# A change to a kernel

A Trainium2 kernel in Tile. Each change is traced through the code before it is run; then its result is given, and at the end why.

## The inputs

From the reference program:

~~~python
D_MODEL = 1024
BATCH = 1
SEQ = 256
DEPTH = 2
CHUNK = 64
N_MIXERS = 2
N_SSD_LAYERS = (DEPTH + 1) // 2
N_ATTN_LAYERS = DEPTH // 2
EPS = 1e-6
SSD_EXPAND = 2
SSD_D_INNER = SSD_EXPAND * D_MODEL
SSD_HEAD_DIM = 64
SSD_HEADS = SSD_D_INNER // SSD_HEAD_DIM
SSD_GROUPS = 4
SSD_HEADS_PER_GROUP = SSD_HEADS // SSD_GROUPS
SSD_STATE = 128
SSD_CONV = 4
SSD_CONV_CH = SSD_D_INNER + 2 * SSD_GROUPS * SSD_STATE
SSD_IN = SSD_D_INNER + SSD_CONV_CH + SSD_HEADS
ATTN_HEADS = 8
ATTN_HEAD_DIM = D_MODEL // ATTN_HEADS // 2
ATTN_V_DIM = 2 * ATTN_HEAD_DIM
ATTN_IN = 3 * D_MODEL
ROPE_THETA = 500000.0
ROPE_DIM = ATTN_HEAD_DIM // 4
Q_BLOCK = 128
D_FF = 2816
FFN_CONV = 3
N_A = DEPTH // 2
N_B = DEPTH - N_A
MEM_LEN = 256
MEM_HEADS = 4
MEM_HEAD_DIM = D_MODEL // 8
MEM_WIDTH = MEM_HEADS * MEM_HEAD_DIM
CONV_DIM = D_MODEL
CONV_WIDTH = 3
FOX_HEADS = 8
FOX_HEAD_DIM = D_MODEL // FOX_HEADS
FOX_WIDTH = FOX_HEADS * FOX_HEAD_DIM
D_FF_2 = ((8 * D_MODEL // 3 + 255) // 256) * 256
def setup_inputs(seed=0):
    out = dict(first_inputs(seed))
    for name, value in second_inputs(seed + 1).items():
        if name != "x":
            out[name + "_2"] = value
    return out
def setup_inputs(seed=0):
    import zlib
    import numpy as np
    out = dict(_drawn_inputs(seed))
    spreads = {}
    factors = {'ssd_conv_b': 2.775,
     'attn_q_norm_g': 2.885,
     'attn_k_norm_g': 2.957,
     'attn_lk1': 3.189,
     'attn_lk2': 5.004,
     'attn_subln_g': 3.048,
     'ffn_conv_b': 3.653,
     'ffn_norm_2': 4.304,
     'mix_norm_2': 2.909,
     'mem_norm_2': 8.0,
     'kv_norm_2': 8.0,
     'final_norm_2': 2.731}
    for name, (base, spread) in spreads.items():
        noise = np.random.default_rng([zlib.crc32(name.encode()), seed]).standard_normal(out[name].shape)
        drawn = base * np.exp(spread * noise) if base else spread * noise
        out[name] = __import__('jax').numpy.asarray(drawn.astype(out[name].dtype))
    for name, factor in factors.items():
        out[name] = (out[name] * factor).astype(out[name].dtype)
    return out
~~~

## The kernel

This version passes the check below. Parts that the changes do not touch are left out, as marked.

~~~python
import math
from contextlib import ExitStack
import numpy as np
import concourse.bass as bass
import concourse.tile as tile
from concourse import mybir
from concourse.masks import make_identity
F32 = mybir.dt.float32
F32R = mybir.dt.float32r
BF16 = mybir.dt.bfloat16
I32 = mybir.dt.int32
AF = mybir.ActivationFunctionType
ALU = mybir.AluOpType
AX = mybir.AxisListType
S = 256
D = 1024
KD = 8
KF = 22
NEG = -1e30
LINE = 64
LAMBDA_INIT = 0.8 - 0.6 * math.exp(-0.3)
INV_FREQ = (1.0, 0.1939227432012558, 0.03760603070259094, 0.007292664609849453,
# ... lines 23 to 27 left out
ROUND = 12582912.0
PI_IN = 3.1415925
COLS = (
    ("nm0", 8), ("nm1", 8), ("nf0", 8), ("nf1", 8), ("ssdn", 16),
    ("f00", 8), ("f01", 8), ("f10", 8), ("f11", 8), ("mx0", 8), ("mx1", 8),
    ("memn", 8), ("kvn", 8), ("fin", 8),
    ("cw0", 24), ("cw1", 24), ("cw2", 24), ("cw3", 24), ("cb", 24),
    ("qg2", 1), ("kg2", 1), ("dtb", 1), ("alog", 1), ("bf", 1), ("subln", 1),
    ("ac0", 8), ("ac1", 8), ("ac2", 8),
# ... lines 37 to 39 left out
COL = {}
NCOL = 0
# ... lines 42 to 44 left out
ROWS = (("dskip", 32), ("qg", 64), ("kg", 64), ("lq1", 64), ("lk1", 64), ("lq2", 64),
        ("lk2", 64), ("invf", 8))
ROW = {}
NROW = 0
# ... lines 49 to 52 left out
    def __init__(self, mv, i):
        self.mv, self.i = mv, i
    def __getitem__(self, at):
        _, k, *rest = at
        if isinstance(k, slice):
            ap = self.mv.span(k.start, k.stop)[:, :, self.i]
        else:
            ap = self.mv[k][:, self.i]
        return ap[:, rest[0]] if rest else ap
class Moving:
    def __init__(self, net, pool, n, tag, base, near):
        self.off = []
        o = 0
        for k in range(n):
            o += ((LINE if k in near else 3 * LINE) - base - o * 4) % 256 // 4
            self.off.append(o)
            o += 2 * S
        self.flat = net.t(pool, [128, o], F32R, tag)
    def __getitem__(self, k):
        o = self.off[k]
        return self.flat[:, o:o + 2 * S].rearrange("p (t s) -> p t s", t=2)
    def span(self, a, b):
        o = self.off[a]
        assert self.off[b - 1] == o + (b - 1 - a) * 2 * S
        return self.flat[:, o:o + (b - a) * 2 * S].rearrange("p (k t s) -> p k t s", t=2, s=S)
    def parts(self):
        return Part(self, 0), Part(self, 1)
class Net:
    def __init__(self, ctx, tc, I, out):
# ... lines 82 to 85 left out
        pool = lambda name, bufs, **k: ctx.enter_context(tc.tile_pool(name=name, bufs=bufs, **k))
# ... lines 87 to 130 left out
        self.rv = self.t(c, [128, NROW], F32, "rv")
        nc.sync.dma_start(out=self.rv, in_=I["rv"].to_broadcast([128, NROW]))
        self.ident = self.t(c, [128, 128], F32, "ident")
        make_identity(nc, self.ident)
# ... lines 135 to 137 left out
        for p in (0, 32):
            nc.vector.tensor_copy(out=self.sel[p:p + 32], in_=self.ident[p:p + 32, p:p + 32])
        self.ones = self.t(c, [128, 128], F32, "ones")
        nc.vector.memset(self.ones, 1.0)
        self.onesr = self.t(c, [128, 128], F32R, "onesr")
        nc.vector.tensor_copy(out=self.onesr, in_=self.ones)
    def spawn(self, gen, delay=0.0, limit=99):
        self.waiting.append((gen, delay, limit))
        self.admit()
    def admit(self):
        while self.waiting and len(self.active) < self.waiting[0][2]:
            gen, delay, _ = self.waiting.pop(0)
            self.uid += 1
            self.active.append([self.now + delay, gen, self.uid])
    def resume(self):
        self.active.sort(key=lambda a: (a[0], a[2]))
        a = self.active[0]
        d = next(a[1], None)
        if d is None:
            self.active.remove(a)
            self.admit()
        else:
            a[0] = max(self.now, a[0]) + d
    def adv(self, us):
        self.now += us
        while self.active and min(a[0] for a in self.active) <= self.now:
            self.resume()
    def drain(self):
        while self.active:
            self.now = max(self.now, min(a[0] for a in self.active))
            self.resume()
    def col(self, name, j=0, n=1, p=128):
        o = COL[name] + j
        return self.cv[0:p, o:o + n]
    def row(self, name):
        o, n = ROW[name]
        return self.rv[:, o:o + n]
    def t(self, pool, shape, dt=F32, tag=None):
        self.uid += 1
        name = f"{tag}_{self.uid}"
        n = math.prod(shape[1:])
        per = LINE // (2 if dt == BF16 else 4)
        if n % per == 0:
            return pool.tile(shape, dt, tag=tag, name=name)
        flat = pool.tile([shape[0], -(-n // per) * per], dt, tag=tag, name=name)[:, :n]
        if len(shape) == 2:
            return flat
        dims = "abcd"[:len(shape) - 1]
        return flat.rearrange(f"p ({' '.join(dims)}) -> p {' '.join(dims)}",
                              **dict(zip(dims, shape[1:])))
    def psum(self, pool, tag):
        return self.t(pool, [128, 512], F32, tag)
    def load(self, src, n):
        raw = self.t(self.wr, [128, 2048], F32, "wr")
        self.nc.sync.dma_start(out=raw[:, :n], in_=src)
        return raw
    def load_tiles(self, src, j, nt):
        raw = self.t(self.wr, [128, 2048], F32, "wr")
        self.nc.sync.dma_start(
            out=raw[:, :nt * 1024].rearrange("p (t c) -> p t c", t=nt),
            in_=src[j:j + nt].rearrange("t p c -> p t c"))
        return raw
    def split(self, raw, c0, n):
        nc = self.nc
        hi = self.t(self.wh, [128, 1024], F32R, "wh")
        lo = self.t(self.wh, [128, 1024], F32R, "wl")
        nc.scalar.activation(out=hi[:, :n], in_=raw[:, c0:c0 + n], func=AF.Copy)
        self.cnt += 1
        pool = self.share and self.cnt % self.share == 0 and (self.norm is None or self.norm.done)
        eng = nc.gpsimd if pool else nc.vector
        eng.tensor_tensor(out=lo[:, :n], in0=raw[:, c0:c0 + n],
                          in1=hi[:, :n].bitcast(F32), op=ALU.subtract)
        return hi, lo
    def mm3(self, ps, wh, wl, xh, xl, first, last):
        mm = self.nc.tensor.matmul
        mm(ps, lhsT=wh, rhs=xh, start=first, stop=False)
        mm(ps, lhsT=wh, rhs=xl, start=False, stop=False)
        mm(ps, lhsT=wl, rhs=xh, start=False, stop=last)
    def tile_T(self, ps, hi, lo, c0, nk, xh, xl, k0=0, KT=KD):
        for k in range(nk):
            c = c0 + k * 128
            self.mm3(ps, hi[:, c:c + 128], lo[:, c:c + 128], xh[:, k0 + k], xl[:, k0 + k],
                     k0 + k == 0, k0 + k == KT - 1)
            self.adv(0.325)
    def tile_out(self, ps, hi, lo, nk, yy, k0, KT, rot):
        for i in range(nk):
            k = (i + rot) % nk
            w = slice(k * 128, k * 128 + 128)
            y = yy[k0 + k]
            self.mm3(ps[:, :S], hi[:, w], lo[:, w], y[:, 0], y[:, 1], k0 + i == 0,
                     k0 + i == KT - 1)
            self.adv(0.325)
    def evac(self, fn):
        self.deferred.append(fn)
        if len(self.deferred) > self.hold and self.norm is not None:
            self.norm.force()
        if self.norm is None or self.norm.done:
            self.flush()
    def flush(self):
        if self.norm is not None:
            self.norm.force()
        fns, self.deferred = self.deferred, []
        for fn in fns:
            fn()
    def lin_T(self, src, j0, ntiles, evac, xh, xl, raw=None, late=False):
        for j in range(0, ntiles, 2):
            nt = min(2, ntiles - j)
            raw = self.load_tiles(src, j0 + j, nt) if raw is None else raw
            if late and j == 0 and nt == 2:
# ... lines 247 to 279 left out
        def ev():
            for b in range(2):
                evac(b, ps[b])
        self.evac(ev)
    def lin_out(self, src, pieces, yy, scale, after, early=0, ready=None,
                rot=0):
        KT = sum(pieces)
        ps = {}
        def part(m, i):
            if i == 0:
                ps[m] = self.psum(self.psA, "psA")
            k0, n = sum(pieces[:i]), pieces[i]
            raw = self.load(src[m][:, k0 * 128:(k0 + n) * 128], n * 128)
            cut = [n] if n <= 8 else [n - n // 2, n // 2]
            q = 0
            for c in cut:
                hi, lo = self.split(raw, q * 128, c * 128)
                self.tile_out(ps[m], hi, lo, c, yy, k0 + q, KT, rot if i else 0)
                q += c
        while ready is not None and len(ready) < pieces[0]:
            self.now = max(self.now, min(a[0] for a in self.active))
            self.resume()
        for m in range(early):
# ... lines 303 to 311 left out
    def make_norm(self, gname, split=True, sq="act", pool=None, base=64):
        return Norm(self, gname, split, sq, self.xp if pool is None else pool, base)
    def square(self, out, x, eng):
        if eng == "act":
            self.nc.scalar.activation(out=out, in_=x, func=AF.Square)
        else:
            e = self.nc.gpsimd if eng == "pool" else self.nc.vector
            e.tensor_tensor(out=out, in0=x, in1=x, op=ALU.mult)
    def rsqrt(self, v, n, pool=None):
        r = self.t(self.sm if pool is None else pool, [128, 8], F32,
                   "rs" if pool is None else "rsk")
        self.nc.gpsimd.tensor_tensor(out=r[:, :n], in0=v, in1=self.mhalf[:, :n], op=ALU.pow)
        return r
    def mulR(self, out, ps, R, nt=2, scale=None):
        parts = [(out, ps, nt)] if not isinstance(ps, list) else [
            (out[:, i:i + 1], p, 1) for i, p in enumerate(ps)]
        for o, p, n in parts:
            p = p[:, :n * S].rearrange("p (t s) -> p t s", t=n)
            if scale is None:
                self.nc.vector.tensor_tensor(out=o, in0=p, in1=self.bc(R, n), op=ALU.mult)
            else:
                self.nc.vector.scalar_tensor_tensor(out=o, in0=p, scalar=scale,
                                                    in1=self.bc(R, n), op0=ALU.mult, op1=ALU.mult)
    def bc(self, ap, n):
        return ap.unsqueeze(1).to_broadcast([128, n, ap.shape[-1]])
class Norm:
    def __init__(self, net, gname, split, sq, pool, base):
        self.n, self.g, self.split = net, gname, split
        self.done = False
        self.sq = sq
        self.keep = None
        self.wait = 5.0
        self.acc = net.t(net.s2, [128, S], F32, "nacc")
        if split:
            self.xh, self.xl = Moving(net, pool, KD, "xx", base, (0,)).parts()
    def step(self, k, x=None):
        n, nc = self.n, self.n.nc
        x = self.n.X[:, k] if x is None else x
        if self.split:
            self.scale(k, x)
        self.add(k, x)
    def add(self, k, x):
# ... lines 354 to 357 left out
        else:
            sq = n.t(n.sm, [128, S], F32, "sq")
            n.square(sq, x, self.sq if self.split or k < KD - 1 else "dve")
            if self.split or k < KD - 1:
                eng = nc.gpsimd if k < KD - 1 else nc.vector
                eng.tensor_tensor(out=self.acc, in0=self.acc, in1=sq, op=ALU.add)
            else:
# ... lines 365 to 367 left out
    def scale(self, k, x):
        n, nc = self.n, self.n.nc
        g = n.col(self.g, k)
        nc.scalar.activation(out=self.xh[:, k], in_=x, func=AF.Copy, scale=g)
        nc.vector.scalar_tensor_tensor(out=self.xl[:, k], in0=x, scalar=g,
                                       in1=self.xh[:, k].bitcast(F32),
                                       op0=ALU.mult, op1=ALU.subtract)
    def chain(self):
        n, nc = self.n, self.n.nc
        ps = n.psum(n.psM, "psM")
        for b in range(2):
            for i, p in enumerate(self.parts):
                nc.tensor.matmul(ps[:, b:b + 1], lhsT=p[:, b * 128:b * 128 + 128],
                                 rhs=n.ones[:, 0:1], start=i == 0,
                                 stop=i == len(self.parts) - 1)
        n.now += 0.85
# ... lines 384 to 387 left out
        if self.split:
# ... lines 389 to 391 left out
            nc.vector.tensor_tensor(out=rl[:, 0:2], in0=self.rN[:, 0:2],
                                    in1=rh[:, 0:2].bitcast(F32), op=ALU.subtract)
            parts = [(n.t(n.s2, [128, S], F32R, "dg"), r, n.onesr)
                     for r in (rh.bitcast(F32), rl)]
        else:
            parts = [(n.t(n.s2, [128, S], F32, "dg"), self.rN, n.ones)]
        for b in range(2):
            c = slice(b * 128, b * 128 + 128)
# ... lines 400 to 407 left out
        ps = n.psum(n.psM, "psM")
        for i, (dg, _, ones) in enumerate(parts):
            nc.tensor.matmul(ps[:, :S], lhsT=ones, rhs=dg, start=i == 0,
                             stop=i == len(parts) - 1)
        n.now += 0.22
# ... lines 413 to 419 left out
    def force(self):
        while not self.done:
            self.n.now = max(self.n.now, min(a[0] for a in self.n.active))
            self.n.resume()
def first_norm(net, gname):
    nm = net.make_norm(gname)
    for k in range(KD):
        nm.scale(k, net.X[:, k])
    def squares():
        for k in range(KD):
            nm.add(k, net.X[:, k])
            if k % 2:
                yield 1
    nm.wait = 5.5
    net.spawn(squares(), 3)
    return nm
def next_norm(net, gname, split=True, pool=None, base=64):
    box = {}
    def after(m):
        if m == 0:
            box["n"] = net.make_norm(gname, split=split, pool=pool, base=base)
        box["n"].step(m)
    return box, after
def ffn(net, nm, up, down, scale, conv, after, base=64):
    nc, tc = net.nc, net.tc
    net.norm = nm
    with ExitStack() as cx:
        gp = cx.enter_context(tc.tile_pool(name="ffg", bufs=1))
        tp = cx.enter_context(tc.tile_pool(name="fft", bufs=2))
        gg = Moving(net, gp, KF, "gg", base, (0, 11))
        gh, gl = gg.parts()
        if conv is not None:
            pads = [net.t(gp, [128, 2, S + 2], F32, f"pad{i}") for i in range(2)]
            for p in pads:
                nc.gpsimd.memset(p[:, :, 0:2], 0.0)
        held = []
        def product(j, s, t, behind):
            p = net.t(tp, [128, S], F32, "p")
            nc.gpsimd.tensor_tensor(out=p, in0=s, in1=t[:, 1], op=ALU.mult)
            with tc.issue_after(behind.ins) if behind is not None else ExitStack():
                nc.scalar.activation(out=gh[:, j], in_=p, func=AF.Copy)
            nc.gpsimd.tensor_tensor(out=gl[:, j], in0=p, in1=gh[:, j].bitcast(F32),
                                    op=ALU.subtract)
        def ev(j, nt, ps):
            j //= 2
            last = None
            if conv is None:
                t = net.t(tp, [128, 2, S], F32, "t")
                net.mulR(t, ps, nm.R)
            else:
                pd = pads[j % 2]
                net.mulR(pd[:, :, 2:], ps, nm.R)
                t = net.t(tp, [128, 2, S], F32, "t")
                for h in range(2):
                    c = j + 22 * h
                    last = nc.scalar.activation(out=t[:, h], in_=pd[:, h, 2:],
                                                func=AF.Identity,
                                                scale=net.col(f"fw{conv}2", c),
                                                bias=net.col(f"fb{conv}", c))
                    for tap in (1, 0):
                        nc.vector.scalar_tensor_tensor(
                            out=t[:, h], in0=pd[:, h, tap:tap + S],
                            scalar=net.col(f"fw{conv}{tap}", c), in1=t[:, h],
                            op0=ALU.mult, op1=ALU.add)
            s = net.t(tp, [128, S], F32, "s")
            nc.scalar.activation(out=s, in_=t[:, 0], func=AF.Silu)
            if conv is None:
                product(j, s, t, None)
                return
            for job in held:
                product(*job, last)
            held[:] = [(j, s, t)]
        net.lin_T(up, 0, 2 * KF, ev, nm.xh, nm.xl, late=True)
        net.flush()
        for job in held:
            product(*job, None)
        net.norm = None
        net.lin_out(down, (11, 11), gg, scale, after, early=0 if conv is None else 2)
class MemKV:
    def __init__(self, net, cx, layer, mkT, mvN, keep, base):
        self.net, self.layer, self.mkT, self.mvN, self.keep = net, layer, mkT, mvN, keep
        self.pool = cx.enter_context(net.tc.tile_pool(name="memp", bufs=1))
        self.base, self.got_v = base, False
    def prep(self):
        net = self.net
        self.nm = nm = net.make_norm("memn", pool=self.pool, base=self.base)
        if self.layer == 0:
            nm.keep = self.keep
            net.memn = nm
        else:
            nm.R, nm.rN, nm.done = net.memn.R, net.memn.rN, True
        def steps():
            mx = net.load(net.I["memT"].rearrange("p k s -> p (k s)"), KD * S)
            for k in range(KD):
                x = mx[:, k * S:k * S + S]
                if self.layer == 0:
                    nm.step(k, x)
                else:
                    nm.scale(k, x)
                yield 0.4
            self.ready = True
        self.ready = False
        net.spawn(steps(), 1)
    def swap(self):
        net = self.net
        net.flush()
        while not self.ready:
            net.now = max(net.now, min(a[0] for a in net.active))
            net.resume()
        net.norm, self.nm2 = self.nm, net.norm
    def back(self):
        self.net.flush()
        self.net.norm = self.nm2
    def keys(self):
        net, nm = self.net, self.nm
        def ev(j, nt, ps):
            net.mulR(self.mkT[:, j:j + nt], ps, nm.R, nt)
        self.swap()
        net.lin_T(net.I["w_mk"][self.layer], 0, 4, ev, nm.xh, nm.xl)
        self.back()
    def values(self):
        net, nm = self.net, self.nm
        def ev(b, ps):
            net.nc.scalar.activation(out=self.mvN[:, b], in_=ps, func=AF.Copy,
                                     scale=nm.rN[:, b:b + 1])
        self.swap()
        net.lin_N(net.I["w_mv"][self.layer], ev, nm.xh, nm.xl)
        self.back()
        self.got_v = True
def softplus_neg_abs(net, pool, x, out, extra=None):
    nc = net.nc
    ab, e, u, z, l = pool
    nc.vector.scalar_tensor_tensor(out=ab, in0=x, scalar=-1.0, in1=x, op0=ALU.mult, op1=ALU.max)
    if extra is None:
        nc.scalar.activation(out=e, in_=ab, func=AF.Exp, scale=-1.0)
    else:
        abx, ex, col = extra
        nc.vector.tensor_scalar(out=abx[:, S:S + 1], in0=col, scalar1=-1.0, scalar2=None,
                                op0=ALU.mult)
        nc.scalar.activation(out=ex, in_=abx, func=AF.Exp, scale=-1.0)
    nc.vector.tensor_scalar(out=u, in0=e, scalar1=1.0, scalar2=None, op0=ALU.add)
    nc.scalar.activation(out=l, in_=u, func=AF.Ln)
    yield 2
    nc.vector.tensor_scalar(out=u, in0=u, scalar1=-1.0, scalar2=None, op0=ALU.add)
    nc.vector.tensor_scalar(out=z, in0=u, scalar1=0.0, scalar2=None, op0=ALU.is_equal)
    nc.vector.tensor_tensor(out=u, in0=u, in1=z, op=ALU.add)
    nc.vector.tensor_tensor(out=l, in0=l, in1=z, op=ALU.add)
    nc.vector.tensor_tensor(out=l, in0=l, in1=e, op=ALU.mult)
    nc.vector.reciprocal(out=u, in_=u)
    nc.vector.tensor_tensor(out=out, in0=l, in1=u, op=ALU.mult)
    yield 2.0
def ssd(net, nm, after):
    nc, tc, I = net.nc, net.tc, net.I
    net.norm = nm
    net.hold = 2
    net.share = 4
    with ExitStack() as cx:
        P = lambda name, bufs: cx.enter_context(tc.tile_pool(name=name, bufs=bufs))
        yp, p1, p2, p3, p4 = (P(f"ss{i}", max(i, 1)) for i in range(5))
        yy = Moving(net, yp, 16, "yy", 192, (0, 8))
        yh, yl = yy.parts()
        pads = [net.t(yp, [128, 2, S + 3], F32, f"pad{i}") for i in range(2)]
        m3 = net.t(yp, [128, 3, 128], F32, "m3")
        ones32 = net.t(yp, [32, 128], F32, "ones32")
        rows = net.t(yp, [128, S], F32, "rows")
        NT = net.t(yp, [128, 2, 128], F32, "NT")
        cc2 = net.t(yp, [64, S], F32R, "cc2")
        got = {"dt": False}
        made = []
        def dt_chain(ps):
            sp = [net.t(p1, [128, 2, 512], F32, tag) for tag in ("xn", "xdt")]
            sp = [q[:32, b, i * S:i * S + S] for q in sp for b in range(2) for i in range(2)]
            x, l = sp[5], sp[6]
            abx = net.t(p1, [128, 512], F32, "xw")[:32, :S + 1]
            ex = net.t(p1, [128, 3, 128], F32, "cbm")[:32].rearrange("p a b -> p (a b)")[:, :S + 1]
            nc.gpsimd.memset(ones32, 1.0)
            nc.gpsimd.memset(rows[64:96, 128:256], 0.0)
            nc.vector.tensor_tensor(out=x, in0=ps[:32, :S], in1=nm.R[:32], op=ALU.mult)
            nc.vector.tensor_scalar(out=x, in0=x, scalar1=net.col("dtb", p=32), scalar2=None,
                                    op0=ALU.add)
            yield from softplus_neg_abs(net, [abx[:, :S], ex[:, :S]] + sp[2:5], x, l,
                                        (abx, ex, net.col("alog", p=32)))
            nc.vector.scalar_tensor_tensor(out=x, in0=x, scalar=0.0, in1=l,
                                           op0=ALU.max, op1=ALU.add)
            nc.vector.tensor_scalar(out=l, in0=x, scalar1=ex[:, S:S + 1], scalar2=-1.0,
                                    op0=ALU.mult, op1=ALU.mult)
            for b in range(2):
                c = slice(b * 128, b * 128 + 128)
                nc.vector.tensor_tensor_scan(out=rows[0:32, c], data0=ones32, data1=l[:, c],
                                             initial=0.0, op0=ALU.mult, op1=ALU.add)
            nc.vector.tensor_copy(out=rows[32:64], in_=x)
            nc.scalar.activation(out=rows[96:128], in_=rows[0:32], func=AF.Exp)
            dec = sp[7][:, :128]
            nc.scalar.activation(out=dec, in_=rows[0:32, 0:128], func=AF.Exp, scale=-1.0,
                                 bias=rows[0:32, 127:128])
            nc.vector.tensor_tensor(out=rows[64:96, 0:128], in0=dec, in1=x[:, 0:128], op=ALU.mult)
            nc.vector.tensor_copy(out=cc2[0:32], in_=rows[0:32])
            nc.vector.tensor_tensor(out=cc2[32:64], in0=rows[0:32], in1=cc2[0:32].bitcast(F32),
                                    op=ALU.subtract)
            nc.gpsimd.memset(m3, 1.0)
            for i in (0, 2):
                nc.gpsimd.affine_select(out=m3[:, i], in_=m3[:, i], compare_op=ALU.is_ge,
                                        fill=0.0, base=0, pattern=[[1, 128]],
                                        channel_multiplier=-1)
            yield 14
            pt = net.psum(net.psM, "psM")
            for b in range(2):
                c = slice(b * 128, b * 128 + 128)
                nc.tensor.transpose(pt[:, c], rows[:, c], net.ident)
            nc.vector.tensor_copy(out=NT.rearrange("p b c -> p (b c)"), in_=pt[:, :S])
            got["dt"] = True
        def ev_dt(j, nt, ps):
            for p in pads:
                nc.gpsimd.memset(p[:, :, 0:3], 0.0)
            net.spawn(dt_chain(ps),0)
        net.lin_T(I["w_ssd"], 0, 1, ev_dt, nm.xh, nm.xl, raw=net.first)
        v8 = lambda a: a.rearrange("p (h e) -> p h e", h=8)
        bcol = lambda a: a.unsqueeze(2).to_broadcast([128, 8, 64])
        def group(g, BT, CT, xT, y):
            while not got["dt"] or (g and g - 1 not in got):
                yield 1.0
            pc = net.psum(net.psM, "psM")
            nc.tensor.matmul(pc[:, 0:256], lhsT=BT[:, 0:128], rhs=CT, start=True, stop=True)
            nc.tensor.matmul(pc[:, 256:384], lhsT=BT[:, 128:256], rhs=CT[:, 128:256],
                             start=True, stop=True)
            cb = net.t(p1, [128, 3, 128], F32, "cbm")
            nc.vector.tensor_tensor(out=cb, in0=pc[:, :384].rearrange("p (i t) -> p i t", i=3),
                                    in1=m3, op=ALU.mult)
            xn = net.t(p1, [128, 2, 512], F32, "xn")
            for b in range(2):
                pt = net.psum(net.psM, "psM")
                for i in range(4):
                    nc.tensor.transpose(pt[:, i * 128:i * 128 + 128],
                                        xT[:, i, b * 128:b * 128 + 128], net.ident)
                nc.scalar.activation(out=xn[:, b], in_=pt, func=AF.Copy)
            net.now += 0.5
            xdt = net.t(p1, [128, 2, 512], F32, "xdt")
            xw = net.t(p1, [128, 512], F32, "xw")
            for b in range(2):
                nc.vector.tensor_tensor(out=v8(xdt[:, b]), in0=v8(xn[:, b]),
                                        in1=bcol(NT[:, b, 32 + 8 * g:40 + 8 * g]), op=ALU.mult)
            nc.gpsimd.tensor_tensor(out=v8(xw), in0=v8(xn[:, 0]),
                                    in1=bcol(NT[:, 0, 64 + 8 * g:72 + 8 * g]), op=ALU.mult)
            def seg(hp):
                pe = net.psum(net.psM, "psM")
                for u in range(2):
                    h = 8 * g + 2 * hp + u
                    sel = net.sel[:, h:h + 1].to_broadcast([64, 128])
                    nc.tensor.matmul(pe[:, u * 256:u * 256 + 256], lhsT=sel, rhs=cc2,
                                     start=True, stop=True)
                net.now += 0.22
                E = net.t(p4, [128, 2, 2, 128], F32, "E")
                for u in range(2):
                    h = 8 * g + 2 * hp + u
                    for b in range(2):
                        nc.vector.tensor_scalar(
                            out=E[:, u, b], in0=pe[:, u * 256 + b * 128:u * 256 + b * 128 + 128],
                            scalar1=NT[:, b, h:h + 1], scalar2=0.0,
                            op0=ALU.subtract, op1=ALU.min)
                Ef = E.rearrange("p u b t -> p (u b t)")
                nc.scalar.activation(out=Ef, in_=Ef, func=AF.Exp)
                nc.gpsimd.tensor_tensor(
                    out=E, in0=E,
                    in1=cb[:, 0:3:2].unsqueeze(1).to_broadcast([128, 2, 2, 128]), op=ALU.mult)
                return E
            Es = [seg(0), seg(1)]
            yield 1
            Es.append(seg(2))
            yield 1.0
            Es.append(seg(3))
            yield 4
            yp2 = [net.psum(net.psY, "psY") for _ in range(2)]
            for hp in range(4):
                E = Es[hp]
                for u in range(2):
                    c = slice((2 * hp + u) * 64, (2 * hp + u) * 64 + 64)
                    for b in range(2):
                        nc.tensor.matmul(yp2[b][:, c], lhsT=E[:, u, b], rhs=xdt[:, b, c],
                                         start=True, stop=True)
                net.now += 0.85
                if hp == 1:
                    for b in range(2):
                        nc.gpsimd.tensor_tensor(
                            out=v8(xn[:, b]), in0=v8(xn[:, b]),
                            in1=bcol(net.row("dskip")[:, 8 * g:8 * g + 8]), op=ALU.mult)
                if hp == 2:
                    po = net.psum(net.psM, "psM")
                    nc.tensor.matmul(po, lhsT=cb[:, 1], rhs=xw, start=True, stop=True)
                    net.now += 0.86
                    tmp = net.t(p1, [128, 512], F32, "xw")
                    nc.vector.tensor_tensor(out=v8(tmp), in0=v8(po),
                                            in1=bcol(NT[:, 1, 96 + 8 * g:104 + 8 * g]),
                                            op=ALU.mult)
                    nc.gpsimd.tensor_tensor(out=xn[:, 1], in0=xn[:, 1], in1=tmp, op=ALU.add)
                yield 1.6
            for b in range(2):
                nc.vector.tensor_tensor(out=y[:, b], in0=yp2[b], in1=xn[:, b], op=ALU.add)
            got[g] = True
        def gate(g, y, zs):
            while g not in got:
                yield 1.0
            ss = net.t(net.sm, [128, 8], F32, "ss")
            for b in range(2):
                nc.gpsimd.tensor_tensor(out=y[:, b], in0=y[:, b], in1=zs[:, b], op=ALU.mult)
                nc.scalar.activation(out=zs[:, b], in_=y[:, b], func=AF.Square,
                                     accum_out=ss[:, b:b + 1])
            vv = net.t(net.sm, [128, 8], F32, "nv")
            nc.vector.tensor_scalar(out=vv[:, 0:2], in0=ss[:, 0:2], scalar1=1.0 / 512,
                                    scalar2=1e-6, op0=ALU.mult, op1=ALU.add)
            rg = net.rsqrt(vv[:, 0:2], 2)
            for b in range(2):
                nc.vector.tensor_scalar(out=y[:, b], in0=y[:, b], scalar1=rg[:, b:b + 1],
                                        scalar2=None, op0=ALU.mult)
            yield 10
            for i2 in range(2):
                pt = net.psum(net.psM, "psM")
                for i in range(2):
                    for b in range(2):
                        ci = i2 * 2 + i
                        nc.tensor.transpose(pt[:, i * 256 + b * 128:i * 256 + b * 128 + 128],
                                            y[:, b, ci * 128:ci * 128 + 128], net.ident)
                for i in range(2):
                    k = 4 * g + i2 * 2 + i
                    made.append(k)
                    src = pt[:, i * 256:i * 256 + 256]
                    gcol = net.col("ssdn", k)
                    nc.scalar.activation(out=yh[:, k], in_=src, func=AF.Copy, scale=gcol)
                    nc.vector.scalar_tensor_tensor(out=yl[:, k], in0=src, scalar=gcol,
                                                   in1=yh[:, k].bitcast(F32),
                                                   op0=ALU.mult, op1=ALU.subtract)
            net.now += 0.86
        ys, zz = {}, {}
        def inner(g):
            BT = net.t(p2, [128, S], F32, "BT")
            CT = net.t(p2, [128, S], F32, "CT")
            xT = net.t(p2, [128, 4, S], F32, "xsT")
            dst = {0: (BT, CT), 2: (xT[:, 0], xT[:, 1]), 4: (xT[:, 2], xT[:, 3])}
            cc = {0: (16 + g, 20 + g), 2: (4 * g, 4 * g + 1), 4: (4 * g + 2, 4 * g + 3)}
            def ev_c(j, nt, ps):
                pd = pads[(j // 2) % 2]
                net.mulR(pd[:, :, 3:], ps, nm.R)
                y = net.t(p2, [128, 2, S], F32, "cvy")
                for h in range(2):
                    c = cc[j][h]
                    nc.scalar.activation(out=y[:, h], in_=pd[:, h, 3:], func=AF.Identity,
                                         scale=net.col("cw3", c), bias=net.col("cb", c))
                    for tap in (2, 1, 0):
                        nc.vector.scalar_tensor_tensor(
                            out=y[:, h], in0=pd[:, h, tap:tap + S],
                            scalar=net.col(f"cw{tap}", c), in1=y[:, h],
                            op0=ALU.mult, op1=ALU.add)
                    nc.scalar.activation(out=dst[j][h], in_=y[:, h], func=AF.Silu)
            net.lin_T(I["w_ssd"], 1 + 6 * g, 6, ev_c, nm.xh, nm.xl)
            net.flush()
            ys[g] = net.t(p3, [128, 2, 512], F32, "y")
            net.spawn(group(g, BT, CT, xT, ys[g]), 7.0, limit=2)
        def outer(g):
            zs = net.t(p3, [128, 2, 512], F32, "zs")
            def ev_z(b, ps):
                nc.scalar.activation(out=zs[:, b], in_=ps, func=AF.Silu, scale=nm.rN[:, b:b + 1])
            net.lin_N(I["w_z"][g], ev_z, nm.xh, nm.xl,
                      raw=[net.second, net.third] if g == 0 else None)
            net.flush()
            zz[g] = zs
        gates = 0
        for o in "z0 g0 g1 z1 g2 g3 z2 z3".split():
            (inner if o[0] == "g" else outer)(int(o[1]))
            net.hold = 1
            if gates in ys and gates in zz:
                net.spawn(gate(gates, ys[gates], zz[gates]), 0, limit=2)
                gates += 1
        net.norm = None
        net.share = 0
        net.lin_out(I["w_ssdo"], (8, 8), yy, 1.0, after, early=3, ready=made)
def attn_tables(net, cp):
    nc, I = net.nc, net.I
    pos = net.t(cp, [128, 2], I32, "pos")
    nc.gpsimd.dma_start(out=pos, in_=I["pos"])
    posf = net.t(cp, [128, 2], F32, "posf")
    nc.vector.tensor_copy(out=posf, in_=pos)
    ang = net.t(cp, [128, 2, 8], F32, "ang")
    for b in range(2):
        nc.vector.tensor_scalar(out=ang[:, b], in0=net.row("invf"), scalar1=posf[:, b:b + 1],
                                scalar2=None, op0=ALU.mult)
    nr = net.t(cp, [128, 2, 8], F32, "nr")
    nc.vector.tensor_scalar(out=nr, in0=ang, scalar1=1.0 / (2.0 * math.pi), scalar2=ROUND,
                            op0=ALU.mult, op1=ALU.add)
    nc.vector.tensor_scalar(out=nr, in0=nr, scalar1=-ROUND, scalar2=None, op0=ALU.add)
    for cst in (TWO_PI_1, TWO_PI_2, TWO_PI_3):
        nc.vector.scalar_tensor_tensor(out=ang, in0=nr, scalar=-cst, in1=ang,
                                       op0=ALU.mult, op1=ALU.add)
    nc.vector.tensor_scalar(out=ang, in0=ang, scalar1=PI_IN, scalar2=-PI_IN,
                            op0=ALU.min, op1=ALU.max)
    sn = net.t(cp, [128, 2, 8], F32, "sn")
    cs = net.t(cp, [128, 2, 8], F32, "cs")
    nc.scalar.activation(out=sn, in_=ang, func=AF.Sin)
    nc.scalar.activation(out=cs, in_=ang, func=AF.Sin, scale=0.5)
    nc.vector.scalar_tensor_tensor(out=cs, in0=cs, scalar=-2.0, in1=cs,
                                   op0=ALU.mult, op1=ALU.mult)
    nc.vector.tensor_scalar(out=cs, in0=cs, scalar1=1.0, scalar2=None, op0=ALU.add)
    rope = net.t(cp, [128, 2, 4, 2, 8], F32, "rope")
    for w, gr in enumerate(("qg", "kg")):
        g1, g2 = net.row(gr)[:, 0:8], net.row(gr)[:, 8:16]
        for i, (gg, tb) in enumerate(((g1, cs), (g2, sn), (g2, cs), (g1, sn))):
            nc.vector.tensor_tensor(out=rope[:, w, i], in0=tb, in1=net.bc(gg, 2),
                                    op=ALU.mult)
    lam = net.t(cp, [128, 2], F32, "lam")
    lt = net.t(cp, [128, 2, 64], F32, "lt")
    for i in range(2):
        nc.vector.tensor_tensor(out=lt[:, i], in0=net.row(f"lq{i + 1}"),
                                in1=net.row(f"lk{i + 1}"), op=ALU.mult)
    nc.vector.tensor_reduce(out=lam, in_=lt, axis=AX.X, op=ALU.add)
    nc.scalar.activation(out=lam, in_=lam, func=AF.Exp)
    nlam = net.t(cp, [128, 1], F32, "nlam")
    nc.vector.scalar_tensor_tensor(out=nlam, in0=lam[:, 0:1], scalar=LAMBDA_INIT,
                                   in1=lam[:, 1:2], op0=ALU.add, op1=ALU.subtract)
    nc.vector.tensor_scalar(out=nlam, in0=nlam, scalar1=-1.0, scalar2=None, op0=ALU.mult)
    sgc = net.t(cp, [128, 1], F32, "sgc")
# ... lines 838 to 844 left out
def diff_attn(net, nm, mkT, mvN, keep, tables, after):
    nc, tc, I = net.nc, net.tc, net.I
    net.norm = nm
    with ExitStack() as cx:
        P = lambda name, bufs: cx.enter_context(tc.tile_pool(name=name, bufs=bufs))
        yp, p1, p2, p3 = P("day", 1), P("da1", 1), P("da2", 2), P("da3", 3)
        yy = Moving(net, yp, 8, "yy", 64, (0, 4))
        yh, yl = yy.parts()
        rope, nlam, sgc, mk1 = tables
        got = {}
        made = []
        def qk_chain(b, ps, qT, which, key):
# ... lines 857 to 865 left out
            r = net.rsqrt(v, 8)
            nc.vector.tensor_tensor(out=t, in0=t, in1=r.unsqueeze(2).to_broadcast([128, 8, 64]),
                                    op=ALU.mult)
            ro = net.t(p2, [128, 4, 8, 8], F32, "ro")
            x1, x2 = t[:, :, 0:8], t[:, :, 8:16]
            for i, a in enumerate((x1, x2, x2, x1)):
                nc.vector.tensor_tensor(out=ro[:, i], in0=a, in1=net.bc(rope[:, which, i, b], 8),
                                        op=ALU.mult)
            nc.vector.tensor_tensor(out=x1, in0=ro[:, 0], in1=ro[:, 1], op=ALU.subtract)
            nc.vector.tensor_tensor(out=x2, in0=ro[:, 2], in1=ro[:, 3], op=ALU.add)
            yield 9
# ... lines 877 to 885 left out
        def head(half, h, qT, kT, vN):
            while got.get(half, 0) < 4:
                yield 1.2
            A = net.t(p3, [128, 2, 384], F32, "A")
# ... lines 890 to 902 left out
            for c in range(2):
# ... lines 904 to 910 left out
                for b in (1, 0):
                    n = 128 * (b + 1)
                    i = 2 * c + b
                    nc.scalar.activation(out=A[:, c, b * 128:b * 128 + n],
                                         in_=ps[:, b * 128:b * 128 + n],
                                         func=AF.Exp, scale=0.125, bias=mx[:, i:i + 1],
                                         accum_out=sums[:, i:i + 1])
            net.now += 1.55
# ... lines 919 to 935 left out
            AT = net.t(p2, [128, 384], F32, "AT")
# ... lines 937 to 970 left out
            nc.vector.scalar_tensor_tensor(out=yl[:, k], in0=pt2[:, :S], scalar=sgc,
                                           in1=yh[:, k].bitcast(F32),
                                           op0=ALU.mult, op1=ALU.subtract)
        mem = MemKV(net, cx, 0, mkT, mvN, keep, 192)
        for half in range(2):
# ... lines 976 to 985 left out
            def evv(b, ps, vN=vN, half=half):
                nc.scalar.activation(out=vN[:, b], in_=ps, func=AF.Copy, scale=nm.rN[:, b:b + 1])
                if b == 1:
                    got["v", half] = True
# ... lines 990 to 997 left out
        net.norm = None
        net.lin_out(I["w_aout"], (4, 4), yy, 1.0, after, early=1, ready=made)
def mem_attn_head(net, p2, h, qT, mkT, mvN, yh, yl, k, mem=None):
# ... lines 1001 to 1012 left out
    A = net.t(p2, [128, 2, S], F32, "mA")
    sums = net.t(net.sm, [128, 8], F32, "sums")
    for b in range(2):
        nc.scalar.activation(out=A[:, b], in_=p3[:, b], func=AF.Exp, scale=scale,
                             bias=mx[:, b:b + 1], accum_out=sums[:, b:b + 1])
    r = net.t(net.sm, [128, 8], F32, "smr")
    nc.vector.reciprocal(out=r[:, :2], in_=sums[:, :2])
# ... lines 1020 to 1029 left out
    AT = net.t(p2, [128, 2, S], F32, "mAT")
# ... lines 1031 to 1040 left out
    nc.vector.tensor_tensor(out=yl[:, k], in0=po[:, :S], in1=yh[:, k].bitcast(F32),
                            op=ALU.subtract)
def mixer_a(net, nm, mkT, mvN, after):
    nc, tc, I = net.nc, net.tc, net.I
    net.norm = nm
    with ExitStack() as cx:
        P = lambda name, bufs: cx.enter_context(tc.tile_pool(name=name, bufs=bufs))
        yp, p2 = P("may", 1), P("ma2", 2)
        yy = Moving(net, yp, 12, "yy", 64, (8,))
        yh, yl = yy.parts()
        cu = net.t(yp, [128, 8, S], F32, "cu")
        qT = net.t(yp, [128, 4, S], F32, "qmT")
        pads = [net.t(yp, [128, S + 2], F32, f"pad{i}") for i in range(2)]
        for p in pads:
            nc.gpsimd.memset(p[:, 0:2], 0.0)
        def ev_q(j, nt, ps):
            net.mulR(qT[:, j:j + 2], ps, nm.R)
            for h in (j, j + 1):
                net.spawn(mem_attn_head(net, p2, h, qT, mkT, mvN, yh, yl, 8 + h), 4, limit=2)
        def ev_cu(j, nt, ps):
            j //= 2
            t = net.t(p2, [128, 2, S], F32, "t")
            net.mulR(t, ps, nm.R)
            pd = pads[j % 2]
            nc.gpsimd.tensor_tensor(out=pd[:, 2:], in0=t[:, 0], in1=t[:, 1], op=ALU.mult)
            nc.scalar.activation(out=cu[:, j], in_=pd[:, 2:], func=AF.Copy,
                                 scale=net.col("ac2", j))
            for tap in (1, 0):
                nc.vector.scalar_tensor_tensor(out=cu[:, j], in0=pd[:, tap:tap + S],
                                               scalar=net.col(f"ac{tap}", j), in1=cu[:, j],
                                               op0=ALU.mult, op1=ALU.add)
        def ev_b(j, nt, ps):
            t = net.t(p2, [128, 2, S], F32, "t")
            net.mulR(t, ps, nm.R)
            nc.gpsimd.tensor_tensor(out=t, in0=t, in1=cu[:, j:j + 2], op=ALU.mult)
            nc.scalar.activation(out=yh[:, j:j + 2], in_=t, func=AF.Copy)
            nc.vector.tensor_tensor(out=yl[:, j:j + 2], in0=t, in1=yh[:, j:j + 2].bitcast(F32),
                                    op=ALU.subtract)
        net.lin_T(I["w_a"], 0, 4, ev_q, nm.xh, nm.xl, late=True)
        net.lin_T(I["w_a"], 4, 16, ev_cu, nm.xh, nm.xl)
        net.lin_T(I["w_a"], 20, 8, ev_b, nm.xh, nm.xl)
        net.flush()
        net.norm = None
        net.lin_out(I["w_ao"], (6, 6), yy, 1.0, after, rot=2)
def kvf(net, nm, gnext, kT, vN, c):
    nc, tc, I = net.nc, net.tc, net.I
    net.norm = nm
    with ExitStack() as cx:
        p1 = cx.enter_context(tc.tile_pool(name="kv1", bufs=1))
        nx = net.make_norm(gnext)
        def steps():
            for k in range(KD):
                nx.scale(k, net.X[:, k])
                yield 2.6
            while not nm.done:
                yield 1.0
            nx.R, nx.rN, nx.done = nm.R, nm.rN, True
        def f_chain(ps):
# ... lines 1099 to 1108 left out
            nc.vector.scalar_tensor_tensor(out=x, in0=x, scalar=0.0, in1=l,
                                           op0=ALU.min, op1=ALU.subtract)
            nc.vector.tensor_tensor_scan(out=c[:8], data0=on, data1=x, initial=0.0,
                                         op0=ALU.mult, op1=ALU.add)
        def ev_k(j, nt, ps):
            net.mulR(kT[:, j:j + 2], ps, nm.R)
# ... lines 1115 to 1118 left out
            def ev_v(b, ps, n=n):
                nc.scalar.activation(out=vN[:, b, n * 512:n * 512 + 512], in_=ps, func=AF.Copy,
                                     scale=nm.rN[:, b:b + 1])
# ... lines 1122 to 1124 left out
        net.norm = None
    return nx
def gates_both_ways(net, c, cc2, cN):
    nc = net.nc
    pt = net.psum(net.psM, "psM")
    for b in range(2):
        nc.tensor.transpose(pt[:, b * 32:b * 32 + 32], c[:, b * 128:b * 128 + 128],
                            net.ident[:32, :32])
    nc.vector.tensor_copy(out=cN, in_=pt[:, :64].rearrange("p (b h) -> p b h", b=2))
    nc.vector.tensor_scalar(out=c, in0=c, scalar1=-1.0, scalar2=None, op0=ALU.mult)
    nc.vector.tensor_copy(out=cc2[0:32], in_=c)
    nc.vector.tensor_tensor(out=cc2[32:64], in0=c, in1=cc2[0:32].bitcast(F32),
                            op=ALU.subtract)
    yield 1
def mixer_b(net, nm, mkT, mvN, kT, vN, cc2, cN, after):
    nc, tc, I = net.nc, net.tc, net.I
    net.norm = nm
    scale = 128.0 ** -0.5
    with ExitStack() as cx:
        P = lambda name, bufs: cx.enter_context(tc.tile_pool(name=name, bufs=bufs))
        yp, p2 = P("mby", 1), P("mb2", 2)
        yy = Moving(net, yp, 12, "yy", 64, (8,))
        yh, yl = yy.parts()
        qmT = net.t(yp, [128, 4, S], F32, "qmT")
        qT = net.t(yp, [128, 8, S], F32, "qT")
        made = []
        nmask = net.t(yp, [128, 128], BF16, "nmask")
        nc.gpsimd.memset(nmask, 0.0)
        nc.gpsimd.affine_select(out=nmask, in_=nmask, compare_op=ALU.is_ge, fill=NEG, base=0,
                                pattern=[[-1, 128]], channel_multiplier=1)
        def ev_q(j, nt, ps):
            net.mulR(qmT[:, j:j + 2], ps, nm.R)
            for h in (j, j + 1):
                net.spawn(mem_attn_head(net, p2, h, qmT, mkT, mvN, yh, yl, 8 + h, mem), 0.7,
                          limit=2)
        def head(h):
            ps = net.psum(net.psM, "psM")
            sel = net.sel[:, h:h + 1].to_broadcast([64, 128])
            mx = net.t(net.sm, [128, 8], F32, "mx")
            for b in (1, 0):
# ... lines 1165 to 1176 left out
            nc.vector.tensor_tensor(out=mx[:, 2:4], in0=mx[:, 0:2], in1=cq, op=ALU.add)
            nc.vector.tensor_tensor(out=mx[:, 4:6], in0=cq, in1=mx[:, 2:4], op=ALU.subtract)
            A = net.t(p2, [128, 384], F32, "fA")
            sums = net.t(net.sm, [128, 8], F32, "sums")
            for b in range(2):
                c = slice(b * 128, b * 128 + 128 * (b + 1))
                nc.scalar.activation(out=A[:, c], in_=ps[:, c], func=AF.Exp,
                                     bias=mx[:, 4 + b:5 + b], accum_out=sums[:, b:b + 1])
            net.now += 1.4
            r = net.t(net.sm, [128, 8], F32, "smr")
# ... lines 1187 to 1196 left out
            AT = net.t(p2, [128, 384], F32, "fAT")
# ... lines 1198 to 1209 left out
            nc.vector.tensor_tensor(out=yl[:, h], in0=po[:, :S], in1=yh[:, h].bitcast(F32),
                                    op=ALU.subtract)
        def ev_f(j, nt, ps):
            net.mulR(qT[:, j:j + 2], ps, nm.R, scale=scale)
            for h in (j, j + 1):
                net.spawn(head(h), 0.4, limit=2)
# ... lines 1216 to 1224 left out
        net.norm = None
        net.lin_out(I["w_bo"], (8, 4), yy, 1.0, after, early=3, ready=made)
def program(ctx, tc, I, out):
    net = Net(ctx, tc, I, out)
    nc = net.nc
    nm = first_norm(net, "nm0")
    box, after = next_norm(net, "nf0")
    ssd(net, nm, after)
    kvp = ctx.enter_context(tc.tile_pool(name="kvp", bufs=1))
# ... lines 1234 to 1236 left out
    b2, after = next_norm(net, "nm1")
    ffn(net, box["n"], I["up0"], I["dn0"], 1.0, 0, after)
    b3, after = next_norm(net, "nf1")
    diff_attn(net, b2["n"], mk, mv, kvp, tables, after)
    b4, after = next_norm(net, "f00")
    ffn(net, b3["n"], I["up1"], I["dn1"], 1.0, 1, after)
    b5, after = next_norm(net, "mx0")
    ffn(net, b4["n"], I["up2"], I["dn2"], 0.5, None, after)
    b6, after = next_norm(net, "f01")
    mixer_a(net, b5["n"], mk, mv, after)
    kvp = ctx.enter_context(tc.tile_pool(name="kvf", bufs=1))
# ... lines 1248 to 1253 left out
    kvx = cx.enter_context(tc.tile_pool(name="kvx", bufs=1))
    b7, after = next_norm(net, "kvn", pool=kvx)
# ... lines 1256 to 1259 left out
    b9, after = next_norm(net, "mx1")
    ffn(net, n8, I["up4"], I["dn4"], 0.5, None, after)
    b10, after = next_norm(net, "f11")
    mixer_b(net, b9["n"], mk, mv, kT, vN, cc2, cN, after)
    b11, after = next_norm(net, "fin", split=False)
    fo = []
    def last(m):
        if m == 0:
            fo.append(net.t(net.xp, [128, 2 * KD, S], F32, "xx"))
        after(m)
        nc.scalar.activation(out=fo[0][:, m], in_=net.X[:, m], func=AF.Copy,
                             scale=net.col("fin", m))
# ... lines 1272 to 1275 left out
    for k in (0, 2, 1, 3, 4, 6, 5, 7):
        if k in (2, 6):
            nc.gpsimd.tensor_tensor(out=fo[:, k], in0=fo[:, k], in1=fn.R, op=ALU.mult)
        else:
            nc.vector.tensor_tensor(out=fo[:, k], in0=fn.ps[:, :S], in1=fo[:, k], op=ALU.mult)
    for k in (0, 2, 4, 6):
        nc.sync.dma_start(out=out[:, k:k + 2], in_=fo[:, k:k + 2])
def pack(inp):
# ... lines 1284 to 1286 left out
    def actT(x):
        return cc(x[0].T.reshape(KD, 128, S).transpose(1, 0, 2))
    def tiles(w):
        K, N = w.shape
        n = -(-N // 128)
        if n * 128 != N:
            w = np.concatenate([w, np.zeros((K, n * 128 - N), w.dtype)], axis=1)
        return w.reshape(K // 128, 128, n, 128).transpose(2, 1, 0, 3).reshape(n, 128, K)
    def nat(w):
        N = w.shape[1] // 512
        return cc(w.reshape(2, 4, 128, N, 512).transpose(3, 0, 2, 1, 4).reshape(N, 2, 128, 2048))
    d = {"xT": actT(a["x"]), "memT": actT(a["mem_2"]),
         "pos": cc(a["positions"][0].reshape(2, 128).T)}
    vec = {
# ... lines 1301 to 1304 left out
        "mx0": a["mix_norm_2"][0], "mx1": a["mix_norm_2"][1], "memn": a["mem_norm_2"],
        "kvn": a["kv_norm_2"], "fin": a["final_norm_2"], "cb": a["ssd_conv_b"][0],
        "dtb": a["ssd_dt_bias"][0], "alog": a["ssd_a_log"][0], "bf": a["b_f_2"],
        "subln": a["attn_subln_g"][0],
# ... lines 1309 to 1317 left out
    for n, key in (("qg2", "attn_q_norm_g"), ("kg2", "attn_k_norm_g")):
        half = np.concatenate([np.ones(16, f), a[key][0][16:]])
        vec[n] = np.concatenate([half, half])
    cv = np.zeros((128, NCOL), f)
# ... lines 1322 to 1362 left out
def kernel(**inputs):
# ... lines 1364 to 1367 left out
    I = {k: nc.dram_tensor(k, v.shape, mybir.dt.from_np(v.dtype), kind="ExternalInput").ap()
         for k, v in arrays.items()}
    out = nc.dram_tensor("outT", (128, KD, S), F32, kind="ExternalOutput").ap()
# ... lines 1371 to 1376 left out
~~~

## The check

Each version is built for the chip and then run in the instruction-level simulator with its race detector on. The run must end, and the outputs must be finite and agree with the reference within bounds. A version can fail by a data race, a semaphore race, a deadlock, NaN or inf, wrong values, a read of memory that it has not written, or a refusal by the build. The simulator fills memory that was never written with NaN and refuses most reads of bytes that still belong to an earlier tile. Tile gives a tile its slot at its first write; tiles of one tag take their slots in the order in which the code first writes them, while other ready work may be reordered; a deadlock over slots is found when the kernel is built.

## Change 1, to the kernel above

~~~diff
--- before.py
+++ after.py
@@ -627,6 +627,8 @@
                 c = slice(b * 128, b * 128 + 128)
                 nc.tensor.transpose(pt[:, c], rows[:, c], net.ident)
             nc.vector.tensor_copy(out=NT.rearrange("p b c -> p (b c)"), in_=pt[:, :S])
+            nc.vector.tensor_scalar(out=NT[:, :, 0:32], in0=NT[:, :, 0:32], scalar1=-1.0,
+                                    scalar2=None, op0=ALU.mult)
             got["dt"] = True
         def ev_dt(j, nt, ps):
             for p in pads:
@@ -672,15 +674,13 @@
                 for u in range(2):
                     h = 8 * g + 2 * hp + u
                     for b in range(2):
-                        nc.vector.tensor_scalar(
-                            out=E[:, u, b], in0=pe[:, u * 256 + b * 128:u * 256 + b * 128 + 128],
-                            scalar1=NT[:, b, h:h + 1], scalar2=0.0,
-                            op0=ALU.subtract, op1=ALU.min)
-                Ef = E.rearrange("p u b t -> p (u b t)")
-                nc.scalar.activation(out=Ef, in_=Ef, func=AF.Exp)
-                nc.gpsimd.tensor_tensor(
-                    out=E, in0=E,
-                    in1=cb[:, 0:3:2].unsqueeze(1).to_broadcast([128, 2, 2, 128]), op=ALU.mult)
+                        nc.scalar.activation(
+                            out=E[:, u, b], in_=pe[:, u * 256 + b * 128:u * 256 + b * 128 + 128],
+                            func=AF.Exp, bias=NT[:, b, h:h + 1])
+                for u in range(2):
+                    nc.vector.scalar_tensor_tensor(
+                        out=E[:, u], in0=E[:, u], scalar=1.0, in1=cb[:, 0:3:2],
+                        op0=ALU.min, op1=ALU.mult)
                 return E
             Es = [seg(0), seg(1)]
             yield 1
~~~

### Trace

1. The diff, hunk by hunk.
- Hunk 1, in `dt_chain`: a VectorE `tensor_scalar` multiplies `NT[:, :, 0:32]` by -1.0 in place, after the copy from `pt` and before `got["dt"] = True`. It touches `NT` ([128, 2, 128] fp32, pool `yp`).
- Hunk 2, in `seg`: four VectorE subtract-and-min instructions, one whole-tile Exp and one GpSimd multiply are removed. Four ScalarE Exp activations now read `pe` (tag `psM`) with `bias=NT[:, b, h:h + 1]`. Two VectorE `scalar_tensor_tensor` instructions apply `min` with 1.0 and multiply by `cb[:, 0:3:2]`. It touches `E` (tag `E`, pool `p4`, 4 slots), `pe`, `NT` and `cb`.

2. Hunk 1: who else reads the negated columns? `NT` is the transpose of `rows`, so column c of `NT[:, b]` is row c of `rows` over tokens b·128 to b·128+127. Columns 0:32 hold the scan, 32:64 hold dt, 64:96 hold `dec * x`, and 96:128 hold Exp of the scan. The other readers take `32 + 8 * g:40 + 8 * g`, `64 + 8 * g:72 + 8 * g` and `96 + 8 * g:104 + 8 * g`; for g = 0 the lowest starts at 32, and for g = 3 the highest ends at 128. Only `seg` reads 0:32, with h = 8g + 2hp + u from 0 to 31. `cc2` is made from `rows`, so it keeps its sign. The negation reaches only the new bias.

3. Order and legality of hunk 1. Its VectorE neighbour is `tensor_copy(out=NT.rearrange(...), in_=pt[:, :S])`, which writes all 256 elements per partition. The Trainium skill, "VectorE: DVE Perf Modes", warns that a same-engine read after write needs a semaphore. Both instructions name the tile `NT` outside any critical section, so Tile tracks the dependency. `group` spins on `while not got["dt"]`, so every reader is traced after the negation. Source and destination are the same fp32 SBUF elements, with no partial overlap.

4. Hunk 2, what is in `pe`. `sel[p:p + 32] = ident[p:p + 32, p:p + 32]` for p = 0 and 32 puts a one at rows h and 32 + h of column h. The matmul `lhsT=sel, rhs=cc2` adds the high and low parts, so `pe[s, u*256 + t] = cum_h[t]` on every partition s. The slices are 0:128 and 128:256 for u = 0, 256:384 and 384:512 for u = 1, all written by the two matmuls. The allocation of `sel` in `__init__` is left out.

5. The arithmetic. ScalarE computes func(scale·in + bias), here exp(cum[t] − cum[s]). The old code computed exp(min(cum[t] − cum[s], 0)), and the new code computes min(exp(cum[t] − cum[s]), 1). For finite results these agree, since exp is monotone and exp(0) = 1. The mask `cb[:, 0:3:2]` has shape [128, 2, 128], as `E[:, u]` has, and index b meets `cb[:, 0]` and `cb[:, 2]` as before.

6. Suspicion: can the unclamped argument overflow? `l = x * ex[:, S:S + 1] * -1.0`, with x = softplus(...) > 0. `abx[:, S] = -alog` and `ex = Exp(-abx)`, so that column is exp(alog) and l = −dt·A < 0. The scan with `initial=0.0` restarts for each 128-token block and falls monotonically. For t ≥ s the argument is at most 0. For t < s, the half that `m3` zeroes, it is positive: the sum of dt·A over tokens t+1 to s. The largest is at t = 0, s = 127, a sum of 127 terms. The removed `op1=ALU.min` with `scalar2=0.0` was the only bound on it before the Exp.

7. Numbers. fp32 exp overflows above about 88.7. Over 127 tokens that needs a mean dt·A of 88.7 / 127 ≈ 0.70 in one head of 32 and one block of 2. With A = 16 a mean dt of 0.044 is enough, with A = 8 it takes 0.088, and with A = 1 it takes 0.70. The draws of `ssd_a_log` and `ssd_dt_bias` are in `first_inputs`, which is not printed, and `factors` scales neither. In the usual SSD draw A reaches about 16 and dt about 0.1, giving 127 × 1.6 ≈ 203 at the top. The input projection is added before the softplus, which is convex, so its spread raises the mean dt further. Sixty-four head and block pairs make a crossing likely, though the printed lines do not prove it.

8. Following the overflow. The activation writes exp(arg) into `E[s, u, b, t]`; past 88.7 that value is not finite in fp32. The Trainium skill, "ScalarE: Activation LUTs", gives +Inf for a +Inf input and describes clamping of out-of-range inputs, without naming the value for a large finite input. The next instruction computes `min(E, 1.0) * cb`. min(+inf, 1.0) = 1.0, and 1.0 × 0.0 = 0.0, where `cb` is the finite C·B product times the zero of `m3`. No inf × 0 is formed, because `op0` is the min. The final values are therefore correct, but inf stands in `E` between the two instructions, and the second one reads it as an input. Non-finite values on the way are a listed failure.

9. PSUM. The readers of `pe` move from VectorE to ScalarE, which may read PSUM. Only ScalarE reads that bank now, after both matmuls, and Tile serializes same-bank pairs of two engines within a tile. The bias is an fp32 [128, 1] SBUF column starting at partition 0, the form used in `bias=mx[:, i:i + 1]`. The next `psM` tile in that slot waits for the four activations.

10. The new VectorE instructions. `E[:, u]` and `cb` are both SBUF, both start at partition 0, and the scalar is an immediate, so the rule on differing start partitions is not met. Each operand has two free dims, fewer than the removed broadcast had. `E[:, u]` is fully written by the activations for b = 0 and 1 before the read. `cb` is written earlier in `group` by `tensor_tensor(out=cb, ...)`.

11. Slots and removed waits. No tile is added or dropped, so space is unchanged. `seg(0)` to `seg(3)` take the four `E` slots, and group g + 1 starts only once `g` is in `got`, after the matmuls that read those tiles are traced. The first write of `E` is now on ScalarE and waits for the previous group's matmuls. Those need `xdt` and the earlier `E`, all traced earlier, so no cycle forms. The removed GpSimd multiply was the last writer of `E` and a reader of `cb`; VectorE takes both roles and Tile draws the edges to `lhsT=E[:, u, b]` and to the release of `cbm`.

12. Weighing. Steps 2 to 5 and 9 to 11 close: no race, unwritten read, deadlock or illegal operand appears. The open fault is the Exp of an unclamped positive sum, met on every schedule in the first head whose block decay exceeds 88.7. It depends on unprinted input draws, and the min restores finite outputs, so a pass remains possible if the decay is small or the transient inf is tolerated. The forecast is that inf in `E` is met first.

Verdict before the run: it produces NaN or inf (chance of passing: 27 in 100).

### Result

The version produced NaN or inf.

~~~text
NonfiniteError: dt.float32@psM_123_757_set:[[512, 128], [1, 128]]_acted has 3125 nonfinite elements, 19.073486328125%
~~~

## Trying a fix

Step 8 found this fault: the Exp that reads `pe`, tag `psM`, produced 3125 nonfinite values of 128 × 128, 19.07%. The 512 in `[512, 128]` is the partition step. The argument for t < s must be bounded before Exp; accumulating `NEG` into `pe` keeps the direct PSUM read.

~~~diff
--- before.py
+++ after.py
@@ -630,4 +630,10 @@
             nc.vector.tensor_scalar(out=NT[:, :, 0:32], in0=NT[:, :, 0:32], scalar1=-1.0,
                                     scalar2=None, op0=ALU.mult)
+            nc.gpsimd.memset(rows, 0.0)
+            for b in range(2):
+                c = slice(b * 128, b * 128 + 128)
+                nc.gpsimd.affine_select(out=rows[:, c], in_=rows[:, c], compare_op=ALU.is_ge,
+                                        fill=NEG, base=0, pattern=[[1, 128]],
+                                        channel_multiplier=-1)
             got["dt"] = True
         def ev_dt(j, nt, ps):
@@ -669,5 +675,7 @@
                     sel = net.sel[:, h:h + 1].to_broadcast([64, 128])
                     nc.tensor.matmul(pe[:, u * 256:u * 256 + 256], lhsT=sel, rhs=cc2,
-                                     start=True, stop=True)
+                                     start=True, stop=False)
+                    nc.tensor.matmul(pe[:, u * 256:u * 256 + 256], lhsT=net.ident, rhs=rows,
+                                     start=False, stop=True)
                 net.now += 0.22
                 E = net.t(p4, [128, 2, 2, 128], F32, "E")
~~~

`rows` has no printed reader after its transposes, so it holds the mask without new space. For t < s, `NEG` makes Exp return zero; elsewhere zero is added and the argument is nonpositive apart from rounding. Each group in the `pe` bank stops before the next starts. The remaining risks are a refusal to mix F32R and F32 matmuls in one group and the handling of -1e30; both look small. Chance of passing: 86 in 100.

The patched version passed the check.

The run confirms that the masked additive term bounds the argument and that the mixed F32R and F32 group is accepted; the patched version was not run on a chip. The patch cures the fault and keeps the direct PSUM read by ScalarE. It adds two matmuls per `seg` and a GpSimd mask build that waits for the transposes of `rows`. The later `min` with 1.0 now trims rounding only.

## Why change 1 failed

The deciding rule comes from the message: a non-finite activation result stops the run, whatever follows. In the original kernel `op1=ALU.min` with `scalar2=0.0` bounded the argument before the Exp.

By the code, likely only the checker objects to the failing version: `op0=ALU.min` with 1.0 comes before the multiply by `cb`, so no inf × 0 forms. This is not run on a chip, and what VectorE's min returns for inf was not tested.

The trace in hindsight. Steps 6 and 8 decided it, and both hold. One number in step 7 is off in its last digit: "with A = 8 it takes 0.088"; 88.7 / (127 × 8) is 0.0873. Step 2 says that columns 64:96 of `NT` hold `dec * x`; that is so for b = 0 only, and for b = 1 they hold the zeros of `nc.gpsimd.memset(rows[64:96, 128:256], 0.0)`. Neither slip bears on the verdict. Step 7 rested on a guess about unprinted draws, and step 4 on left-out lines for `sel`. The result settles both doubts of step 12: the decay is large enough to overflow the Exp, and the transient inf is not tolerated. The message names the activation's own result, so the stop comes before the read that step 8 follows. "The final values are therefore correct" is not run. The patched version passes with the masked half bounded before the Exp.

To carry over. When a clamp moves from the argument of an Exp to its result, compute the largest argument over the whole tile, including the half that a mask zeroes later, and compare it with about 88.7 for fp32.
